# A change to a kernel

A Trainium2 kernel in Tile. Each change is traced through the code before it is run; then its result is given, and at the end why.

## The inputs

From the reference program:

~~~python
D_MODEL = 1024
BATCH = 1
SEQ = 256
DEPTH = 2
PLE_DIM = 256
HEAD_DIM = 64
DIFF_HEADS = 4
DSA_HEADS = 8
IDX_HEADS = 8
IDX_DIM = 64
TOPK_MAX = 256
N_GROUPS = 4
EXPERTS_PER_GROUP = 8
TOP_K_IN_GROUP = 2
D_EXPERT = 256
ROPE_THETA = 500000.0
ROT_DIM = HEAD_DIM // 4
Q_BLOCK = 128
LN_EPS = 1e-5
NEG_INF = -1e30
ALPHA = (2 * DEPTH) ** 0.25
BETA = (8 * DEPTH) ** -0.25
DIFF_WIDTH = DIFF_HEADS * 2 * HEAD_DIM
DSA_WIDTH = DSA_HEADS * HEAD_DIM
SPLIT_SIZES = (DIFF_WIDTH, DIFF_WIDTH, DIFF_WIDTH, DSA_WIDTH, DSA_WIDTH, DSA_WIDTH,
               IDX_HEADS * IDX_DIM, IDX_DIM, IDX_HEADS, D_MODEL, D_MODEL)
W_IN_COLS = sum(SPLIT_SIZES)
kernel_name = 'hybrid_diffattn_dsa_hiermoe_deepnorm'
_drawn_inputs = setup_inputs
def setup_inputs(seed: int = 0) -> dict:
    key = jax.random.key(seed)
    ks = jax.random.split(key, 24)
    L, D = DEPTH, D_MODEL
    G, E, F = N_GROUPS, EXPERTS_PER_GROUP, D_EXPERT
    nrm = lambda k, shape, scale: jax.random.normal(k, shape, jnp.float32) * scale
    return {
        'x': nrm(ks[0], (BATCH, SEQ, D), 1.0),
        'p': nrm(ks[1], (L, BATCH, SEQ, PLE_DIM), 1.0),
        'positions': jnp.broadcast_to(jnp.arange(SEQ, dtype=jnp.int32), (BATCH, SEQ)),
        'w_in': nrm(ks[2], (L, D, W_IN_COLS), D ** -0.5),
        'diff_lambda': nrm(ks[3], (L, 4, HEAD_DIM), 0.1),
        'diff_subln_g': 1.0 + nrm(ks[4], (L, 2 * HEAD_DIM), 0.01),
        'w_branch_diff': nrm(ks[5], (L, DIFF_WIDTH, D), DIFF_WIDTH ** -0.5),
        'w_branch_dsa': nrm(ks[6], (L, DSA_WIDTH, D), DSA_WIDTH ** -0.5),
        'w_out': nrm(ks[7], (L, D, D), BETA * D ** -0.5),
        'ln1_g': 1.0 + nrm(ks[8], (L, D), 0.01),
        'ln1_b': nrm(ks[9], (L, D), 0.01),
        'w_route_group': nrm(ks[10], (L, D, G), D ** -0.5),
        'b_route_group': nrm(ks[11], (L, G), 0.01),
        'w_route_expert': nrm(ks[12], (L, D, G * E), D ** -0.5),
        'b_route_expert': nrm(ks[13], (L, G * E), 0.01),
        'w_exp_gate': nrm(ks[14], (L, G, E, D, F), D ** -0.5),
        'w_exp_up': nrm(ks[15], (L, G, E, D, F), D ** -0.5),
        'w_exp_down': nrm(ks[16], (L, G, E, F, D), BETA * F ** -0.5),
        'w_ple': nrm(ks[17], (L, PLE_DIM, D), BETA * PLE_DIM ** -0.5),
        'w_ple_gate': nrm(ks[18], (L, D, D), D ** -0.5),
        'ln2_g': 1.0 + nrm(ks[19], (L, D), 0.01),
        'ln2_b': nrm(ks[20], (L, D), 0.01),
    }
def setup_inputs(seed=0):
    import zlib
    import numpy as np
    out = dict(_drawn_inputs(seed))
    spreads = {}
    factors = {'diff_lambda': 3.643,
     'diff_subln_g': 8.0,
     'ln1_g': 3.157,
     'ln1_b': 2.774,
     'b_route_group': 5.384,
     'b_route_expert': 6.103,
     'ln2_g': 3.479,
     'ln2_b': 3.238}
    for name, (base, spread) in spreads.items():
        noise = np.random.default_rng([zlib.crc32(name.encode()), seed]).standard_normal(out[name].shape)
        drawn = base * np.exp(spread * noise) if base else spread * noise
        out[name] = __import__('jax').numpy.asarray(drawn.astype(out[name].dtype))
    for name, factor in factors.items():
        out[name] = (out[name] * factor).astype(out[name].dtype)
    return out
~~~

## The kernel

This version passes the check below. Parts that the changes do not touch are left out, as marked.

~~~python
import math
from contextlib import ExitStack
import numpy as np
import concourse.bass as bass
import concourse.tile as tile
from concourse import mybir
from concourse.bass import ds
from concourse._compat import with_exitstack
F32 = mybir.dt.float32
F32R = mybir.dt.float32r
BF16 = mybir.dt.bfloat16
I32 = mybir.dt.int32
AF = mybir.ActivationFunctionType
OP = mybir.AluOpType
AX = mybir.AxisListType
PSUM = bass.MemoryType.PSUM
D = 1024
S = 256
DEPTH = 2
P = 128
KT = D // P
TT = S // P
HD = 64
ROT = 16
HALF = 8
THETA = 500000.0
TOPK = 64
NG, EPG = 4, 8
NE = NG * EPG
FE = 256
PLE = 256
EPS = 1e-5
NEG = -1e30
GONE = -3e38
TAKEN = -3.2e38
ALPHA = (2 * DEPTH) ** 0.25
FAR = 1000.0
NFIX = 6
NBIG = 12
SEC = ["iq", "sq", "sk", "sv", "dq", "dk", "dv", "ga0", "ga1", "gb0", "gb1"]
N_IN = 4 * len(SEC)
O_BR = N_IN
O_OUT = O_BR + 8
O_PLE = O_OUT + 8
O_PLG = O_PLE + 2
O_EXP = O_PLG + 8
N_SLOT = O_EXP + 6 * NE
class Arena:
    def __init__(self, n):
        self.n, self.clock, self.low = n, 0, n
        self.free_at = {b: b - n for b in range(n)}
    def take(self, load, young):
        assert self.free_at, "the arena is full"
        order = sorted(self.free_at, key=self.free_at.get)
        b = order[0] if load else order[max(0, len(order) - 1 - young)]
        del self.free_at[b]
        self.low = min(self.low, len(self.free_at))
        return b
    def give(self, b):
        self.clock += 1
        assert b not in self.free_at
        self.free_at[b] = self.clock
@with_exitstack
def tile_hybrid_trunk(ctx: ExitStack, tc: tile.TileContext, x_in, xT_in, pT_in, pos_in, ws, wik, wrt, lnv,
                      brt, lamv, sublnv, out, places=46, t2b=4, young=4, gsb=1, hTb=2, silb=2, nring=5, early=(4, 5, 6), nahead=4, apart=8, npre=36, wA=1, wB=1, wC=1, wD=1, wE=3, inorder=2, e0=3, e1=3,  nearly_=0, peng_=1, ifat=10, im=0, df=0, dh=15, nol=0, diag=1, rpool='0000', lastemb=1, lastat=6, pre_if=((0,4),(0,5)), engs=None, nemb=1, nwarm=9, nfine=2, nah=4, o1=False, o2=True, o3=True, o4=True, order2=True, pa=2, pb=7, f1=True):
    nc = tc.nc
    V, A, G = nc.vector, nc.scalar, nc.gpsimd
    class Tensor:
        last = None
        def matmul(self, *a, **k):
            self.last = nc.tensor.matmul(*a, **k)
        def transpose(self, *a, **k):
            self.last = nc.tensor.transpose(*a, **k)
    PE = Tensor()
    def behind(*instructions):
        c = ExitStack()
        for i in instructions:
            if i is not None:
                c.enter_context(tc.issue_after(i.ins))
        return c
    def in_turn():
        return tc.issue_after(PE.last.ins)
    cp = ctx.enter_context(tc.tile_pool(name="cp", bufs=1))
    wk = ctx.enter_context(tc.tile_pool(name="wk", bufs=2))
    ps = ctx.enter_context(tc.tile_pool(name="ps", bufs=4, space=PSUM))
    cnt = [0]
    def nm(s):
        cnt[0] += 1
        return f"{s}_{cnt[0]}"
    def acc():
        return ps.tile([P, 512], F32, tag="acc", bufs=4, name=nm("acc"))
    def bank():
        return ps.tile([P, 512], F32, tag="mm", bufs=4, name=nm("mm"))
    def wt(shape, dt, tag, bufs):
        return wk.tile(shape, dt, tag=tag, bufs=bufs, name=nm(tag))
    arena = Arena(places)
    class Held:
        def __init__(self, shape, dt=F32, load=False, place=None):
            self.b = arena.take(load, young) if place is None else place
            self.t = wk.tile([P, 1024], dt, tag=f"a{self.b}", bufs=1, name=nm("a"))
            if len(shape) == 2:
                names = "a b"
                self.v = self.t[:, :shape[0] * shape[1]].rearrange("p (a b) -> p a b", a=shape[0])
            else:
                self.v = self.t[:, :shape[0]]
        def free(self):
            arena.give(self.b)
    def free(*hs):
        for h in hs:
            h.free()
    def load(l, i, shape):
        r = Held(shape, load=True)
        nc.sync.dma_start(r.t, ws[l, i])
        return r
    class Split:
        def __init__(self, nb):
            self.hi = [Held([4, S], F32R) for _ in range(nb // 4)]
            self.lo = [Held([4, S], F32R) for _ in range(nb // 4)]
        def get(self, k, t):
            ts = slice(t * P, (t + 1) * P)
            return self.hi[k // 4].v[:, k % 4, ts], self.lo[k // 4].v[:, k % 4, ts]
        def put(self, q, t, src):
            ts = slice(t * P, (t + 1) * P)
            split(self.hi[q].v[:, :, ts], self.lo[q].v[:, :, ts], src)
        def free(self):
            free(*self.hi, *self.lo)
    def t2(shape, dt=F32):
        return wt(shape, dt, "t2", t2b)
    def bcast_load(src, offset, n, t):
        nc.sync.dma_start(t, bass.AP(tensor=src.tensor, offset=src.offset + offset, ap=[[0, P], [1, n]]))
    copied = [None, None]
    def split(hi, lo, src, eng=V):
        copied[0] = A.activation(hi, src, AF.Copy)
        copied[1] = eng.tensor_tensor(lo, src, hi, op=OP.subtract)
    if nwarm:
        z = t2([P, 512], BF16)
        V.memset(z, 0.0)
        b = bank()
        for _ in range(nwarm):
            PE.matmul(b, z[:, :P], z, start=True, stop=True)
        A.activation(wt([P, 1], F32, "one", 1), z[:, :1], AF.Sin)
    xT = Split(KT)
    ahead, ready = [], []
    nearly, peng = nearly_, peng_
    x0 = [Held([4, S]) for _ in range(2)]
    for k in range(0, KT, 2):
        w = Held([2, 512], load=True)
        ahead.append(w)
        step = 1 if k < nfine else 2
        for i in range(0, 2, step):
            c = slice(k % 4 + i, k % 4 + i + step)
# ... lines 152 to 157 left out
    identr = cp.tile([P, P], F32R, name="identr")
    ident = identr.bitcast(F32)
    identb = cp.tile([P, P], BF16, name="identb")
    trib = cp.tile([P, P], BF16, name="trib")
    onesb = cp.tile([P, P], BF16, name="onesb")
    cmb = cp.tile([P, P + S], BF16, name="cmb")
    iom = cp.tile([P, P], F32, name="iom")
    kbon = cp.tile([P, NE], F32, name="kbon")
    krank = cp.tile([P, NE], F32, name="krank")
    kid = cp.tile([P, 2], F32, name="kid")
    caps = cp.tile([1, NE], F32, name="caps")
    mhalf = cp.tile([P, 4], F32, name="mhalf")
    nlams = cp.tile([P, DEPTH], F32, name="nlams")
    cs = cp.tile([P, TT, HALF], F32, name="cs")
    sn = cp.tile([P, TT, HALF], F32, name="sn")
    def causal(t):
        return cmb[:, P * t:P * t + P * (t + 1)]
    def constants():
        posi = cp.tile([P, TT], I32, name="posi")
        A.dma_start(posi, pos_in)
        jp = t2([P, S], I32)
        G.iota(jp, pattern=[[1, S]], base=0, channel_multiplier=-1)
        jpf = t2([P, S])
        V.tensor_copy(jpf, jp)
        V.tensor_scalar(identr, jpf[:, :P], 0.0, None, op0=OP.is_equal)
# ... lines 183 to 185 left out
        for t in range(TT):
            V.tensor_scalar(causal(t), jpf[:, :P * (t + 1)], float(t * P), NEG, op0=OP.is_gt, op1=OP.mult)
        G.iota(iom, pattern=[[1, P]], base=-int(FAR), channel_multiplier=0, allow_small_or_imprecise_dtypes=True)
        G.iota(kbon, pattern=[[-1, NE]], base=NE - 1, channel_multiplier=0, allow_small_or_imprecise_dtypes=True)
        V.tensor_scalar(kbon[:, :NFIX], kbon[:, :NFIX], 1.0e6, None, op0=OP.add)
        G.iota(krank, pattern=[[1, NE]], base=0, channel_multiplier=0, allow_small_or_imprecise_dtypes=True)
        G.iota(kid[:, 0:1], pattern=[[0, 1]], base=0, channel_multiplier=1, allow_small_or_imprecise_dtypes=True)
        V.tensor_scalar(kid[:, 1:2], kid[:, 0:1], float(NFIX), 1.0e6, op0=OP.is_lt, op1=OP.mult)
        V.tensor_tensor(kid[:, 1:2], kid[:, 1:2], kid[:, 0:1], op=OP.subtract)
# ... lines 195 to 202 left out
        posf = cp.tile([P, TT], F32, name="posf")
# ... lines 204 to 217 left out
        PIF = 3.14159250259
# ... lines 219 to 226 left out
    def factors(lv):
        lp = t2([P, DEPTH, 2, HD])
        lvv = lv.v.rearrange("p (l a b d) -> p l a b d", l=DEPTH, a=2, b=2)
        le = wt([P, DEPTH, 2], F32, "le", 1)
        for l in range(DEPTH):
            V.tensor_tensor(lp[:, l], lvv[:, l, :, 0, :], lvv[:, l, :, 1, :], op=OP.mult)
        lv.free()
        V.tensor_reduce(le, lp, axis=AX.X, op=OP.add)
        A.activation(le, le, AF.Exp)
        V.tensor_tensor(nlams, le[:, :, 1], le[:, :, 0], op=OP.subtract)
        for l in range(DEPTH):
            V.tensor_scalar(nlams[:, l:l + 1], nlams[:, l:l + 1], -(0.8 - 0.6 * math.exp(-0.3 * l)), None, op0=OP.add)
    def mm3(o, xs, wh, wl, start, stop):
        PE.matmul(o, xs[0], wh, start=start, stop=False)
        PE.matmul(o, xs[0], wl, start=False, stop=False)
        PE.matmul(o, xs[1], wh, start=False, stop=stop)
    def parts(w, ring=None, eng=V, old=False):
        if ring:
            ring.append(ring.pop(0))
        r = Held([2, 512], F32R, load=old, place=ring[-1] if ring else None)
        split(r.v[:, 0, :], r.v[:, 1, :], w, eng)
        return r
    def proj(l, first, nk, xs, apart=0, ahead=(), ready=()):
        o = [acc() for _ in range(TT)]
        late = []
        def mm(t, kt, w):
            mm3(o[t], xs.get(kt, t), w.v[:, 0, :], w.v[:, 1, :], kt == 0, kt == nk - 1)
        for s in range(nk // 2):
# ... lines 255 to 270 left out
        for kt, w in late:
            mm(1, kt, w)
            w.free()
        return o
    def small_T(o, xs, kt, wh, wl):
        hi, lo = xs.hi[kt // 4].v[:, kt % 4, :], xs.lo[kt // 4].v[:, kt % 4, :]
        PE.matmul(o, wh, hi, start=kt == 0, stop=False)
        PE.matmul(o, wl, hi, start=False, stop=False)
        PE.matmul(o, wh, lo, start=False, stop=kt == KT - 1)
    def transpose4(src, xs, q, t):
        b = bank()
        for j in range(4):
            PE.transpose(b[:, j * P:(j + 1) * P], src[:, j * P:(j + 1) * P], ident)
        xs.put(q, t, b.rearrange("p (j q) -> p j q", j=4))
    def wide(i, l):
        r = Held([D])
        nc.sync.dma_start(r.v[0:1], lnv[l, i:i + 1])
        G.partition_broadcast(r.v, r.v[0:1])
        return r
    def halves(x):
        return [[x[t].v[:, h * 512:(h + 1) * 512] for h in range(2)] for t in range(TT)]
    class Norm:
        def __init__(self, z, y, g, b, done, resid=None):
            self.z, self.y, self.g, self.b, self.done, self.resid = z, y, g, b, done, resid
            self.st = wt([P, TT, 2, 6], F32, "st", 1)
            self.mv = wt([P, TT, 2], F32, "mv", 1)
            self.rs = wt([P, TT, 1], F32, "rs", 1)
        def stats(self, t):
            for h in range(2):
                if self.resid:
                    self.resid(t, h)
                V.bn_stats(self.st[:, t, h, :], self.z[t][h])
            V.bn_aggr(self.mv[:, t, :], self.st[:, t])
            V.tensor_scalar(self.rs[:, t], self.mv[:, t, 1:2], EPS, None, op0=OP.add)
            return G.tensor_tensor(self.rs[:, t], self.rs[:, t], mhalf[:, :1], op=OP.pow)
        def apply(self, t, ordered=False):
            i = None
            for h in range(2):
                c = slice(h * 512, (h + 1) * 512)
                y = self.y[t].v[:, c]
                with behind(i if ordered else None):
                    V.scalar_tensor_tensor(y, self.z[t][h], self.mv[:, t, 0:1], self.g[:, c], op0=OP.subtract, op1=OP.mult)
                i = V.scalar_tensor_tensor(y, y, self.rs[:, t], self.b[:, c], op0=OP.mult, op1=OP.add)
                self.done(t, h)
            return i
    def rope(q, nh, E):
        cb = cs[:, :, None, :].to_broadcast([P, TT, nh, HALF])
        sb = sn[:, :, None, :].to_broadcast([P, TT, nh, HALF])
        qa, qb = q[:, :, :, 0:HALF], q[:, :, :, HALF:ROT]
        r = t2([P, 4, TT, 8, HALF])
        E.tensor_tensor(r[:, 0, :, :nh], qa, cb, op=OP.mult)
        E.tensor_tensor(r[:, 1, :, :nh], qb, sb, op=OP.mult)
        E.tensor_tensor(r[:, 2, :, :nh], qb, cb, op=OP.mult)
        E.tensor_tensor(r[:, 3, :, :nh], qa, sb, op=OP.mult)
        E.tensor_tensor(qa, r[:, 0, :, :nh], r[:, 1, :, :nh], op=OP.subtract)
        E.tensor_tensor(qb, r[:, 2, :, :nh], r[:, 3, :, :nh], op=OP.add)
    def heads_T(o, scale, late=False):
        q, qT = Held([TT, 512]), Held([4, S])
        for t in range(TT):
            A.activation(q.v[:, t, :], o[t], AF.Copy)
        rope(q.v.rearrange("p t (h d) -> p t h d", d=HD), 8, V)
        def turned_():
            for t in range(TT):
                b = bank()
                for j in range(4):
                    PE.transpose(b[:, j * P:(j + 1) * P], q.v[:, t, j * P:(j + 1) * P], ident)
                A.activation(qT.v[:, :, t * P:(t + 1) * P], b.rearrange("p (j q) -> p j q", j=4), AF.Copy, scale=scale)
            q.free()
# ... lines 339 to 344 left out
    for l in range(DEPTH):
# ... lines 346 to 423 left out
        def softmax_rows(b, per, nk, sums):
            mx = wt([P, 4], F32, "mx", 4)
            V.tensor_reduce(mx[:, :per], b.rearrange("p (a k) -> p a k", k=nk), axis=AX.X, op=OP.max, negate=True)
            e = t2([P, 512])
            for i in range(per):
                A.activation(e[:, i * nk:(i + 1) * nk], b[:, i * nk:(i + 1) * nk], AF.Exp, bias=mx[:, i:i + 1],
                             accum_out=sums[i])
            return e
        def keys_first(e, n):
            b = bank()
            for j in range(n):
                PE.transpose(b[:, j * P:(j + 1) * P], e[:, j * P:(j + 1) * P], ident)
            eT = t2([P, 512])
            A.activation(eT[:, :n * P], b[:, :n * P], AF.Copy)
            return eT
        def projected_values(o):
            r = Held([TT, 512])
            for t in range(TT):
                A.activation(r.v[:, t, :], o[t], AF.Copy)
            return r
        def sparse(sq, sk, sv, ybT, t):
# ... lines 445 to 466 left out
        def diff(dq, dk, dv, yaT, t):
# ... lines 468 to 473 left out
            for j0 in range(0, 4, per):
                bb = scores(dq, dk, t, j0, per, causal(t)[:, t * P:] if diag else causal(t))
                e0 = softmax_rows(bb[0], per, nk, [s0[:, j0 + i:j0 + i + 1] for i in range(per)])
                e1 = softmax_rows(bb[1], per, nk, [s1[:, j0 + i:j0 + i + 1] for i in range(per)])
                js = slice(j0, j0 + per)
                V.reciprocal(cf[:, js], s1[:, js])
                V.scalar_tensor_tensor(cf[:, js], cf[:, js], nlam, s0[:, js], op0=OP.mult, op1=OP.mult)
                for i in range(per):
                    c = slice(i * nk, (i + 1) * nk)
                    V.scalar_tensor_tensor(e0[:, c], e1[:, c], cf[:, j0 + i:j0 + i + 1], e0[:, c], op0=OP.mult,
                                           op1=OP.add)
                eT = keys_first(e0, 4)
                for i in range(per):
                    h = j0 + i
# ... lines 488 to 491 left out
            V.reciprocal(s0, s0)
            y = t2([P, 512])
            yv = y.rearrange("p (h d) -> p h d", d=P)
            V.tensor_tensor(yv, ya.rearrange("p (h d) -> p h d", d=P), s0[:, :, None].to_broadcast([P, 4, P]),
                            op=OP.mult)
            y2 = t2([P, 512])
            V.tensor_tensor(y2, y, y, op=OP.mult)
            ms = wt([P, 4], F32, "ms", 2)
# ... lines 500 to 505 left out
        def gate(h, i):
            g = Held([TT, 512])
            o = proj(l, 28 + 8 * i + 4 * h, KT, xT)
            for t in range(TT):
                A.activation(g.v[:, t, :], o[t], AF.Sigmoid)
            return g
        qs = float(HD ** -0.5)
        index_key()
        def then(o, *qs):
            for q in qs:
                if hasattr(q, "later"):
                    with in_turn():
                        q.later()
            return o
        with behind(*(lasts if l and o4 else ())):
            o = proj(l, 4, KT, xT)
        sq = heads_T(o, qs, dh & 1)
        if im == 0: index_mask(iq, 0)
        if l == 0:
            lv = Held([DEPTH * 4 * HD])
            nc.sync.dma_start(lv.v, bass.AP(tensor=lamv.tensor, offset=lamv.offset, ap=[[0, P], [1, DEPTH * 4 * HD]]))
        sk = heads_T(then(proj(l, 8, KT, xT), sq), 1.0, dh & 2)
        if im >= 1: index_mask(iq, 0)
        if im <= 1: index_mask(iq, 1)
        sv = projected_values(then(proj(l, 12, KT, xT), sk))
        if im >= 2: index_mask(iq, 1)
        iq.free()
        dq = heads_T(proj(l, 16, KT, xT), qs, dh & 4)
        ybT = Split(4)
        if l == 0:
            with tc.issue_after(copied[0].ins):
                factors(lv)
        sparse(sq, sk, sv, ybT, 0)
        dk = heads_T(then(proj(l, 20, KT, xT), dq), 1.0, dh & 8)
        sparse(sq, sk, sv, ybT, 1)
        free(sq, sk, sv)
        dv = projected_values(then(proj(l, 24, KT, xT), dk))
        yaT = Split(4)
        sg = wt([P, P], F32, "sg", 1)
        bcast_load(sublnv, l * P, P, sg)
        V.tensor_scalar(sg, sg, 1.0 - (0.8 - 0.6 * math.exp(-0.3 * l)), None, op0=OP.mult)
        gates = [gate(0, 0)]
        later = [diff(dq, dk, dv, yaT, 0)]
        gates.append(gate(0, 1))
        later.append(diff(dq, dk, dv, yaT, 1))
        free(dq, dk, dv)
        br = wt([P, 36], F32, "br", 1)
        bcast_load(brt, l * 36, 36, br)
        pT = wt([P, 2, S], F32, "pT", 1)
        nc.sync.dma_start(pT, pT_in[l])
        if l == 0:
            x = [Held([D], load=True) for _ in range(TT)]
            for t in range(TT):
                nc.sync.dma_start(x[t].v, x_in[:, t, :])
        gates.append(gate(1, 0))
        later[0]()
        gates.append(gate(1, 1))
        later[1]()
        xT.free()
        mT = Split(KT)
        for h in range(2):
            o = proj(l, O_BR + 4 * h + 2, 4, ybT)
            ms = [t2([P, 512]) for _ in range(TT)]
            for t in range(TT):
                V.tensor_tensor(ms[t], o[t], gates[2 * h + 1].v[:, t, :], op=OP.mult)
            o = proj(l, O_BR + 4 * h, 4, yaT)
            for t in range(TT):
                m = t2([P, 512])
                V.tensor_tensor(m, o[t], gates[2 * h].v[:, t, :], op=OP.mult)
                V.tensor_tensor(m, m, ms[t], op=OP.add)
# ... lines 576 to 578 left out
        free(yaT, ybT)
        lng, lnb = wide(0, l), wide(1, l)
        wr36 = Held([KT, 36])
        nc.sync.dma_start(wr36.v, wrt[l])
        o = [None, None]
        for h in range(2):
            o[h] = proj(l, O_OUT + 4 * h, KT, mT, apart * h)
        mT.free()
        for b in ring:
            arena.give(b)
        one = wt([P, 1], F32, "one", 1)
        A.activation(one, gates[3].v[:, 1, 0:1], AF.Exp)
        free(*gates[2:])
        def add_mix(t, h):
            xv = x[t].v[:, h * 512:(h + 1) * 512]
            V.scalar_tensor_tensor(xv, xv, ALPHA, o[h][t], op0=OP.mult, op1=OP.add)
        wple = {}
        class Embed:
            def __init__(self, q):
                self.q = q
                self.w = [load(l, O_PLG + 2 * q + k4, [4, 256]) for k4 in range(2)]
                if q % 2 == 0:
                    wple[q // 2] = load(l, O_PLE + q // 2, [4, 256])
            def run(self, t):
                self.products(t)
                self.gate()
                self.add(t)
            def products(self, t, some=range(KT + 2)):
                q, ts = self.q, slice(t * P, (t + 1) * P)
                if 0 in some:
                    self.b = bank()
                b = self.b
                for k in some:
                    if k < KT:
                        PE.matmul(b[:, :256], xtT[k // 4].v[:, k % 4, ts], self.w[k // 4].v[:, k % 4, :], start=k == 0,
                                  stop=False)
                    else:
                        PE.matmul(b[:, 256:], pT[:, k - KT, ts], wple[q // 2].v[:, 2 * (q % 2) + k - KT, :], start=False,
                                  stop=k == KT + 1)
            def gate(self):
                b = self.b
                g = wt([P, 256], F32, "sil", silb)
                A.activation(g, b[:, :256], AF.Sigmoid)
                V.tensor_tensor(g, g, b[:, 256:], op=OP.mult)
                e = t2([P, 2, 256], F32R)
                split(e[:, 0, :], e[:, 1, :], g)
                self.e = e
            def add(self, t):
                q, e = self.q, self.e
                yq = ya[t][q // 2][:, (q % 2) * 256:(q % 2 + 1) * 256]
                for i in range(2):
                    PE.matmul(yq, identr, e[:, i, :], start=False, stop=False)
                if t == TT - 1:
                    free(*self.w)
                    if q % 2:
                        wple[q // 2].free()
        xtT = [Held([4, S]) for _ in range(2)]
        logits = bank()
        ya = [[acc() for _ in range(2)] for _ in range(TT)]
        alphai = wt([P, 2 * P], F32, "hT", hTb)[:, :P]
        V.tensor_scalar(alphai, ident, ALPHA, None, op0=OP.mult)
        emb = {0: Embed(0)}
        def turn(t, h):
            b = bank()
            for j in range(4):
                PE.transpose(b[:, j * P:(j + 1) * P], x[t].v[:, h * 512 + j * P:h * 512 + (j + 1) * P], ident)
            A.activation(xtT[h].v[:, :, t * P:(t + 1) * P], b.rearrange("p (j q) -> p j q", j=4), AF.Copy)
        def route(t, some=range(KT)):
            for k in some:
                PE.matmul(logits[:, t * 36:(t + 1) * 36], xtT[k // 4].v[:, k % 4, t * P:(t + 1) * P], wr36.v[:, k, :],
                          start=k == 0, stop=k == KT - 1)
        def residual(t, h):
            PE.matmul(ya[t][h], alphai, x[t].v[:, h * 512:(h + 1) * 512], start=True, stop=False)
        def normed(t, h):
            if t == 0:
                turn(t, h)
            elif h == 0:
                for f in (lambda: residual(0, 0), lambda: route(0), lambda: emb[0].products(0, range(0, wA)),
                          lambda: turn(1, 0)):
                    with in_turn():
                        f()
            else:
                for f in (lambda: emb[0].products(0, range(wA, wB)), lambda: turn(1, 1), lambda: route(1, range(4)),
                          lambda: emb[0].products(0, range(wB, wC)), lambda: route(1, range(4, KT)),
                          lambda: residual(0, 1), lambda: residual(1, 0), lambda: residual(1, 1)):
                    with in_turn():
                        f()
                if wD > wC:
                    with in_turn():
                        emb[0].products(0, range(wC, wD))
        norm = Norm(halves(x), x, lng.v, lnb.v, normed, add_mix)
        for t in range(TT):
            norm.stats(t)
            norm.apply(t, o1 and t == 1)
        free(lng, lnb, wr36)
        lv = logits[:, :TT * 36].rearrange("p (t n) -> p t n", t=TT)
# ... lines 675 to 707 left out
        mk32 = wt([P, TT, NG, EPG], BF16, "mk32", 1)
        V.tensor_tensor(mk32, two[:, :, None, :].to_broadcast([P, TT, NG, EPG]), ohb, op=OP.mult)
        mkf = mk32.rearrange("p t g e -> p t (g e)")
        cw = wt([P, TT, NE], F32, "cw", 1)
        posm = wt([P, TT, NE], F32, "posm", 1)
        def places_of(b, mask, cols):
            n = cols.stop - cols.start
            PE.matmul(b[:, 0:n], trib, mask[:, 0, :], start=True, stop=True)
            PE.matmul(b[:, n:2 * n], onesb, mask[:, 0, :], start=True, stop=False)
            PE.matmul(b[:, n:2 * n], trib, mask[:, 1, :], start=False, stop=True)
            V.scalar_tensor_tensor(posm[:, :, cols], mask, -FAR, b[:, :2 * n].rearrange("p (t e) -> p t e", t=TT),
                                   op0=OP.mult, op1=OP.add)
        groups = [(r, 2) for r in range(0, NFIX, 2)] + [(r, 4) for r in range(NBIG, NE, 4)] + \
            [(r, 2) for r in range(NFIX, NBIG, 2)]
        def gather(gs, xg, halves=(0, 1)):
            for k4 in halves:
                b = bank()
                for k in range(4):
                    ks = slice((4 * k4 + k) * P, (4 * k4 + k + 1) * P)
                    for t in range(TT):
                        PE.matmul(b[:, k * P:(k + 1) * P], x[t].v[:, ks], gs[:, t, :], start=t == 0, stop=t == TT - 1)
                A.activation(xg.v[:, 4 * k4:4 * k4 + 4, :], b.rearrange("p (k s) -> p k s", k=4), AF.Copy)
        def ways(gs, weights, sT):
            n = weights.shape[-1]
            b = bank()
            for t in range(TT):
                PE.transpose(b[:, t * P:(t + 1) * P], gs[:, t, :], ident)
            for t in range(TT):
                PE.matmul(b[:, 2 * P:2 * P + n], gs[:, t, :], weights[:, t, :], start=t == 0, stop=t == TT - 1)
            V.tensor_copy(sT, b[:, :2 * P].rearrange("p (t q) -> p t q", t=TT))
            return b[:, 2 * P:2 * P + n]
        marked = [None]
        def marks_of(gi):
            r0, n = groups[gi]
            w = P // n
            gs = wt([P, TT, P], F32, "gs", gsb)
            marked[0] = V.tensor_tensor(gs.rearrange("p t (e s) -> p t e s", e=n),
                            iom[:, None, None, :w].to_broadcast([P, TT, n, w]),
                            posm[:, :, r0:r0 + n, None].to_broadcast([P, TT, n, w]), op=OP.is_equal)
            return gs
        def ways_of(gi, gs):
            r0, n = groups[gi]
            w = P // n
            sT = wt([P, TT, P], F32R, "sT", 2)
            bw = ways(gs, cw[:, :, r0:r0 + n], sT)
            wsl = wt([P, 1], F32, "wsl", 3)
            for i in range(n):
                V.tensor_copy(wsl[i * w:(i + 1) * w], bw[i * w:(i + 1) * w, i:i + 1])
            return sT, wsl
        def slots_of(gi):
            gs, xg = marks_of(gi), Held([KT, P])
            gather(gs, xg)
            return xg, *ways_of(gi, gs)
        b = bank()
        places = bank()
        with in_turn():
            for t in range(TT):
                PE.matmul(b[:NE, 0:NE], onesb[:, :NE], mkf[:, t, :], start=t == 0, stop=t == TT - 1)
            for t in range(TT):
                PE.matmul(b[:NE, NE:NE + 2], mkf[:, t, :], onesb[:, :2], start=t == 0, stop=t == TT - 1)
        with in_turn():
            places_of(places, mkf[:, :, :NFIX], slice(0, NFIX))
        gs = marks_of(0)
        with tc.issue_after(marked[0].ins):
            e8 = wt([P, TT, 8], F32, "e8", 1)
            V.tensor_scalar(mxr[:, 2, :], m8[:, :, 0], -1.0, None, op0=OP.mult)
            for t in range(TT):
                A.activation(e8[:, t, :], el[:, t, :], AF.Exp, bias=mxr[:, 2, t:t + 1])
            w8 = wt([P, TT, EPG], F32, "w8", 1)
            V.tensor_tensor(w8, e8, two, op=OP.mult)
            V.tensor_reduce(mxr[:, 3, :], w8, axis=AX.X, op=OP.add)
            V.tensor_tensor(mxr[:, 3, :], mxr[:, 3, :], mxr[:, 1, :], op=OP.mult)
            V.reciprocal(mxr[:, 3, :], mxr[:, 3, :])
            comb = wt([P, TT, NG, EPG], F32, "el4", 1)
            for t in range(TT):
                V.scalar_tensor_tensor(comb[:, t], w8[:, t, None, :].to_broadcast([P, NG, EPG]), mxr[:, 3, t:t + 1],
                                       ohb[:, t], op0=OP.mult, op1=OP.mult)
            cbf = comb.rearrange("p t g e -> p t (g e)")
            first = Held([KT, P])
            key = wt([NE, NE], F32, "key", 1)
            V.scalar_tensor_tensor(key, b[:NE, 0:NE], float(NE), kbon[:NE], op0=OP.mult, op1=OP.add)
            kcol = wt([NE, 3], F32, "kcol", 1)
            V.tensor_copy(kcol[:, 0:1], b[:NE, NE:NE + 1])
            V.scalar_tensor_tensor(kcol[:, 1:2], kcol[:, 0:1], float(NE), kid[:NE, 1:2], op0=OP.mult, op1=OP.add)
            V.tensor_scalar(key, key, kcol[:, 1:2], None, op0=OP.is_gt)
            V.tensor_reduce(kcol[:, 2:3], key, axis=AX.X, op=OP.add)
            perm = wt([NE, NE], F32, "key", 1)
            V.tensor_scalar(perm, krank[:NE], kcol[:, 2:3], None, op0=OP.is_equal)
            V.tensor_copy(cw[:, :, :NFIX], cbf[:, :, :NFIX])
        with in_turn():
            emb[0].products(0, range(wD, wE))
        with in_turn():
            gather(gs, first, (0,))
        b = bank()
        with in_turn():
            PE.matmul(b[0:1, 2 * NE:3 * NE], kid[:NE, 0:1], perm, start=True, stop=True)
            PE.matmul(b[0:1, 3 * NE:4 * NE], kcol[:, 0:1], perm, start=True, stop=True)
        ids = wt([1, NE], I32, "ids", 1)
        V.tensor_copy(ids, b[0:1, 2 * NE:3 * NE])
        over = wt([NE, NE], F32, "over", 1)[0:1]
        V.tensor_tensor(over, b[0:1, 3 * NE:4 * NE], caps, op=OP.subtract)
        with in_turn():
            b2 = bank()
            for t in range(TT):
                PE.transpose(b2[:NE, t * P:(t + 1) * P], cbf[:, t, :], ident)
            combT = wt([P, S], F32, "hT", hTb)[:NE]
            A.activation(combT, b2[:NE, :S], AF.Copy)
        cmx = wt([1, 1], F32, "cmx", 1)
        V.tensor_reduce(cmx, over, axis=AX.X, op=OP.max)
# ... lines 817 to 820 left out
        def between():
            with in_turn():
                gather(gs, first, (1,))
            with in_turn():
                for t in range(TT):
                    PE.matmul(b[:, t * NE:(t + 1) * NE], combT[:, t * P:(t + 1) * P], perm, start=True, stop=True)
            with in_turn():
                r = ways_of(0, gs)
            ranked = wt([P, TT, NG, EPG], F32, "el4", 1).rearrange("p t g e -> p t (g e)")
            V.tensor_copy(ranked, b[:, :2 * NE].rearrange("p (t e) -> p t e", t=TT))
# ... lines 831 to 834 left out
        def fetch(gi, j):
            r0, n = groups[gi]
            if r0 >= NFIX and gi not in ranks:
                ranks[gi] = [nc.sync.value_load(ids[0:1, r0 + i:r0 + i + 1], min_val=0, max_val=NE - 1)
                             for i in range(n)]
            fetched[gi, j] = [Held([2, 512], load=True) for _ in range(n)]
            for i in range(n):
                if r0 < NFIX:
                    src = ws[l, O_EXP + 6 * (r0 + i) + j]
                else:
                    src = ws[l, ds(O_EXP + 6 * ranks[gi][i] + j, 1)].rearrange("o p n -> (o p) n")
                nc.sync.dma_start(fetched[gi, j][i].t, src)
        def weights_of(gi, js):
            for j in js:
                if (gi, j) not in fetched:
                    fetch(gi, j)
            return [fetched.pop((gi, j)) for j in js]
        def hidden_act(gu, wsl, sil):
            A.activation(sil, gu[:, :FE], AF.Sigmoid)
            V.scalar_tensor_tensor(sil, sil, wsl, gu[:, :FE], op0=OP.mult, op1=OP.mult)
            V.tensor_tensor(sil, sil, gu[:, FE:], op=OP.mult)
            return sil
        def turned(sil):
            b = bank()
            for f in range(2):
                PE.transpose(b[:, f * P:(f + 1) * P], sil[:, f * P:(f + 1) * P], ident)
            hT = wt([P, 2 * P], F32, "hT", hTb).rearrange("p (f s) -> p f s", f=2)
            A.activation(hT, b[:, :2 * P].rearrange("p (f s) -> p f s", f=2), AF.Copy)
            return hT
        def halves_of(yp):
            y = t2([P, 512], F32R), t2([P, 512], F32R)
            split(*y, yp)
            return y
        def combine(y, sT, h, t, stop=False):
            PE.matmul(ya[t][h], sT[:, t, :], y[0], start=False, stop=False)
            PE.matmul(ya[t][h], sT[:, t, :], y[1], start=False, stop=stop)
        def rest(r, start, chunks):
            er = nc.sync.value_load(ids[0:1, ds(r, 1)], min_val=0, max_val=NE - 1)
            def weights(j):
                w = Held([2, 512])
                nc.sync.dma_start(w.t, ws[l, ds(O_EXP + 6 * er + j, 1)].rearrange("o p n -> (o p) n"))
                return w
            pe_ = wt([P, TT, 1], F32, "pe", 1)
            V.tensor_copy(pe_, posm[:, :, ds(r, 1)])
            ce = wt([P, TT, 1], F32, "ce", 1)
            V.tensor_copy(ce, cw[:, :, ds(r, 1)])
            for c in range(chunks):
                g1 = wt([P, TT, P], F32, "gs", gsb)
                for t in range(TT):
                    V.tensor_scalar(g1[:, t, :], iom, float(start + P * c), pe_[:, t, :], op0=OP.add, op1=OP.is_equal)
                xg = Held([KT, P])
                gather(g1, xg)
                sT = t2([P, TT, P], F32R)
                bw = ways(g1, ce, sT)
                wsl = wt([P, 1], F32, "wsl", 3)
                V.tensor_copy(wsl, bw)
                gu = bank()
                for j in range(4):
                    w = weights(j)
                    for k in range(2):
                        kt = 2 * j + k
                        PE.matmul(gu, xg.v[:, kt, :], w.v[:, k, :], start=kt == 0, stop=kt == KT - 1)
                    w.free()
                xg.free()
                hT = turned(hidden_act(gu, wsl, t2([P, FE])))
                yp = [bank() for _ in range(2)]
                for f in range(2):
                    w = weights(4 + f)
                    for h in range(2):
                        PE.matmul(yp[h], hT[:, f, :], w.v[:, h, :], start=f == 0, stop=f == 1)
                    w.free()
                for h in range(2):
                    y = halves_of(yp[h])
                    for t in range(TT):
                        combine(y, sT, h, t)
        for i in range(npre // 2):
            fetch(i // 6, i % 6)
        for q in range(1, 1 + nemb):
            emb[q] = Embed(q)
        def front(gi, xg, sT, wsl, between=None):
            r0, n = groups[gi]
            w = P // n
            sl = [slice(i * w, (i + 1) * w) for i in range(n)]
            wr = weights_of(gi, range(4))
            gu = bank()
            for kt in range(KT):
                for i in range(n):
                    PE.matmul(gu[sl[i], :], xg.v[:, kt, sl[i]],
                              wr[kt // 2][i].v[:, kt % 2, :], start=kt == 0, stop=kt == KT - 1)
                if kt % 2:
                    free(*wr[kt // 2])
                if kt == KT // 2 - 1 and between:
                    sT, wsl = between()
            xg.free()
            return hidden_act(gu, wsl, wt([P, FE], F32, "sil", silb)), sT
        def back(gi, sil, sT):
            ysplit.clear()
            ysplits.clear()
            r0, n = groups[gi]
            w = P // n
            sl = [slice(i * w, (i + 1) * w) for i in range(n)]
            wr = weights_of(gi, range(4, 6))
            if gi == last and l < DEPTH - 1:
                ahead.extend(load(l + 1, i, [2, 512]) for i in range(len(ahead), KT // 2))
                ready.extend(parts(r.v[:, k, :], eng=G) for r in ahead[:nearly] for k in range(2))
            hT = turned(sil)
            ys = []
            for h in range(2):
                yp = bank()
                for f in range(2):
                    for i in range(n):
                        PE.matmul(yp[sl[i], :], hT[:, f, sl[i]], wr[f][i].v[:, h, :], start=f == 0, stop=f == 1)
                y = halves_of(yp)
                ysplits.append(copied[0])
                ysplit.append(copied[1])
                ys.append(y)
                for t in range(TT):
                    if gi < last:
                        combine(y, sT, h, t)
            free(*wr[0], *wr[1])
            return ys
        last = len(groups) - 1
        ysplit, ysplits, powers = [], [], []
        with in_turn():
            held = front(0, first, None, None, between)
        others = bank()
        with in_turn():
            places_of(others, mks[:, :, NFIX:], slice(NFIX, NE))
        for gi in range(len(groups)):
            if gi == e1:
                emb[0].products(0, range(wE, KT + 2))
                emb[0].gate()
                emb[0].add(0)
            if gi == e0:
                emb[0].run(1)
            if gi in early:
                q = 1 + early.index(gi)
                if q not in emb:
                    emb[q] = Embed(q)
                emb[q].run(0)
                if q < 3:
                    emb[q].run(1)
            if gi == ifat:
                for i, j in pre_if:
                    fetch(gi + i, j)
                if l < DEPTH - 1:
                    ahead.extend(load(l + 1, i, [2, 512]) for i in range(nah))
                most = nc.values_load(cmi[0:1, 0:1], min_val=0, max_val=S)
                with tc.If(most > 0):
                    with tc.For_i(0, NBIG, 1) as r:
                        rest(r, 64, 2)
                    with tc.For_i(NBIG, NE, 1) as r:
                        rest(r, 32, 1)
            after = front(gi + 1, *slots_of(gi + 1)) if gi + 1 < len(groups) else None
            if gi == lastat and (l == DEPTH - 1 or lastemb == 2):
                emb[3].run(1)
            ys, sT = back(gi, *held), held[1]
            held = after
            if gi == last - 1:
                lng, lnb = wide(2, l), wide(3, l)
                xn = [Held([D]) for _ in range(TT)]
                if l < DEPTH - 1:
                    xT = Split(KT)
        free(*xtT)
        def finish(t, h):
            c = slice(h * 512, (h + 1) * 512)
            if l < DEPTH - 1:
                transpose4(xn[t].v[:, c], xT, h, t)
            else:
                nc.sync.dma_start(out[:, t, c], xn[t].v[:, c])
        norm = Norm(ya, xn, lng.v, lnb.v, finish)
        ends = []
        for t in range(TT):
            if t == 1 and l < DEPTH - 1 and lastemb < 2:
                with behind(ends[0] if f1 else None):
                    emb[3].gate()
                emb[3].add(1)
            for h in range(2):
                combine(ys[h], sT, h, t, True)
            if t == 0 and l < DEPTH - 1 and lastemb < 2:
                emb[3].products(1)
            with behind((ysplit[1] if o3 else None) if t == 0 else (copied[1] if order2 else None)):
                power = norm.stats(t)
            ends.append(power)
            ends[t:] = [norm.apply(t, o2)]
            powers.append(power)
        lasts = copied[:]
        if l < DEPTH - 1:
            for k in range(KT):
                with behind(ysplits[min(k, 1)], powers[0] if k >= pa else None, powers[1] if k >= pb else None):
                    ready.append(parts(ahead[k // 2].v[:, k % 2, :], eng=G, old=True))
            free(*ahead)
        free(lng, lnb, *x)
# ... lines 1028 to 1038 left out
    def rows(w):
        return w.reshape(-1, 2, P, w.shape[-1]).transpose(0, 2, 1, 3).reshape(-1, P, 1024)
# ... lines 1041 to 1052 left out
        gu = e[:, :4].reshape(NE, 4, P, 2, 2, FE)
# ... lines 1054 to 1071 left out
def kernel(**inputs):
# ... lines 1073 to 1078 left out
    args = [nc.dram_tensor(n, a.shape, _mybir.dt.from_np(a.dtype), kind="ExternalInput").ap() for n, a in arrays.items()]
    o = nc.dram_tensor("out", (P, TT, D), _mybir.dt.float32, kind="ExternalOutput").ap()
# ... lines 1081 to 1086 left out
~~~

## The check

Each version is built for the chip and then run in the instruction-level simulator with its race detector on. The run must end, and the outputs must be finite and agree with the reference within bounds. A version can fail by a data race, a semaphore race, a deadlock, NaN or inf, wrong values, a read of memory that it has not written, or a refusal by the build. The simulator fills memory that was never written with NaN and refuses most reads of bytes that still belong to an earlier tile. Tile gives a tile its slot at its first write; tiles of one tag take their slots in the order in which the code first writes them, while other ready work may be reordered; a deadlock over slots is found when the kernel is built. The race detector takes semaphore waits and drains, with what follows from them, as order. Queue order serves between TensorE's matmuls and transposes, except in the row-tile case below; on another engine it does not order a compute instruction's write after an earlier compute instruction's read, whatever the distance. It also counts as data races, when nothing orders them, two engines on one PSUM bank and 32-partition quadrant, reads included; two matmuls from different row tiles of one tiling mode into one bank and quadrant; and two Pool instructions in which different Q7 cores both read or both write the same 16 partitions, the cores being counted from each operand's start partition. A wait on an engine's compute instruction covers its earlier compute instructions. Most reads of SBUF or PSUM bytes last written under another tensor's name are refused, padding included.

## Change 1, to the kernel above

~~~diff
--- before.py
+++ after.py
@@ -551,7 +551,7 @@
         free(dq, dk, dv)
         br = wt([P, 36], F32, "br", 1)
         bcast_load(brt, l * 36, 36, br)
-        pT = wt([P, 2, S], F32, "pT", 1)
+        pT = t2([P, 2, S])
         nc.sync.dma_start(pT, pT_in[l])
         if l == 0:
             x = [Held([D], load=True) for _ in range(TT)]
@@ -884,7 +884,7 @@
                     V.tensor_scalar(g1[:, t, :], iom, float(start + P * c), pe_[:, t, :], op0=OP.add, op1=OP.is_equal)
                 xg = Held([KT, P])
                 gather(g1, xg)
-                sT = t2([P, TT, P], F32R)
+                sT = wt([P, TT, P], F32R, "sT", 2)
                 bw = ways(g1, ce, sT)
                 wsl = wt([P, 1], F32, "wsl", 3)
                 V.tensor_copy(wsl, bw)
@@ -896,7 +896,7 @@
                         PE.matmul(gu, xg.v[:, kt, :], w.v[:, k, :], start=kt == 0, stop=kt == KT - 1)
                     w.free()
                 xg.free()
-                hT = turned(hidden_act(gu, wsl, t2([P, FE])))
+                hT = turned(hidden_act(gu, wsl, wt([P, FE], F32, "sil", silb)))
                 yp = [bank() for _ in range(2)]
                 for f in range(2):
                     w = weights(4 + f)
~~~

### Trace

1. Hunks in order.
- Hunk 1: `pT` moves from its own tag (bufs 1) to `t2([P, 2, S])`, tag "t2", four slots (`t2b=4`), F32.
- Hunk 2: `sT` in `rest` moves from "t2" to "sT", two slots, F32R, same shape.
- Hunk 3: the activation buffer in `rest` moves from "t2" to "sil", two slots, [P, 256] F32.

2. Sizes. `pT` takes 2*256*4 = 2048 bytes, the same as `t2([P, 512])`, so the t2 slot does not grow. `sT` takes 2*128*4 = 1024 bytes, as in `ways_of`. The "sil" tile takes 1024 bytes, as in `front`. SBUF shrinks by the old `pT` tag, 2 KiB per partition.

3. Lifetime of `pT`. It is written by `nc.sync.dma_start(pT, pT_in[l])` and read by `PE.matmul(b[:, 256:], pT[:, k - KT, ts], ...)` in `products`. In layer 1 the last read is `emb[3].run(1)` at gi 6. In layer 0 it is `emb[3].products(1)` in the final loop. One t2 slot is pinned, which leaves three for everything in between. Slots come from a free pool, so a long holder does not stop the others from cycling.

4. Can `pT` get a slot? Its first write follows those of `diff` for t=1, whose return closures may still hold a `y` each (partly left out). Two such tiles plus `pT` make three of four, and `y2` dies at its reduction. The slot is found.

5. Mixing: `ms[0]`, `ms[1]`, `m` and `pT` fill four. The second `m` waits for the first, or for `ms[0]`, which the add for t=0 finishes reading. The consumer of `m` is left out, but `ms[0]` is free after `V.tensor_tensor(m, m, ms[t], op=OP.add)`. This closes without depending on the missing lines. Routing lines 675 to 707 are left out and stay an unseen part of the count.

6. Ordinary groups: `back` makes `y` for h=0 (two slots) and then the hi of h=1 (the third). The lo waits for `combine(y, sT, 0, t)`, issued for gi < last before h=1. Those matmuls need only h=0 data and `sT`. `gate` takes one slot for `e`, freed by the matching `add`; its write precedes the later `y` tiles in code. No cycle.

7. Last group, layer 0. `back` skips `combine`, so four tiles y00, y01, y10, y11 are wanted while `pT` is live: five against four. Is this a deadlock? y00, y01, y10 take the three free slots, and y11 waits. `combine(ys[1], sT, 1, 0, True)` waits for y11. `emb[3].products(1)` is written later, but it reads only `xtT`, `emb[3].w`, `wple` and `pT`, and writes a new "mm" bank. Its predecessor in that tag, the second `yp`, is filled from `hT` and weights and needs no t2 slot. Four mm slots hold that `yp` and the new bank. The `behind` edges cover `gate` and `norm.stats`, not `products(1)`. It is ready work and may go ahead, releasing `pT`. The two `combine(ys[0], ...)` calls on `ya[0][0]` and `ya[1][0]` are likewise ready and release y00 and y01. Two exits exist.

8. Next, `emb[3].gate()` wants `e`. With y11 placed, `combine(ys[0], sT, 0, 1, True)` frees y00; it writes `ya[1][0]`, while `emb[3].add(1)` writes `ya[1][1]`, so no data edge forces it behind `add`. `gate` also follows `ends[0]`, which needs y11 and the t=0 combines, all obtainable.

9. `rest` under `If` at gi 10. "sT": `held` keeps group 10's tile and group 9's was consumed by `back(9)`, leaving one slot. Chunk 0's `sT` ends with its last `combine`; chunk 1's write in `ways` waits for it, and nothing in chunk 0 needs chunk 1. "sil": `held` keeps one; the other ends at the transposes in `turned`. The t2 demand is now four `y` tiles over three slots. `combine` for h=0 comes before h=1, so y hi and lo recycle inside the body.

10. Orders and names. Each read of `pT` has its DMA as writer under that name; all 2*256 columns are filled. In `rest`, `V.tensor_copy(sT, ...)` writes all of `sT`, and the Sigmoid writes all 256 columns of sil first. A DMA into a reused t2 slot follows the release of the old tile by Tile's semaphores. A DMA's completion count signals landed data only at the full 16 (the Trainium skill, DMA: Bandwidth & Descriptors); Tile generates that wait.

11. Operands: F32 `pT` against F32 weights is unchanged, as is F32R `sT` against F32R `y`. Engines and partitions stay the same, and no PSUM tile changes.

12. Weighing: no certain fault appears. The riskiest access is y11's write in layer 0's last group, closed by the ready `emb[3].products(1)` and `combine(ys[0], sT, 0, 1, True)`. The residual risk is a slot deadlock, there or in left-out t2 users. A pass is forecast.

Verdict before the run: it passes the check (chance of passing: 73 in 100).

### Result

The version deadlocked.

~~~text
DeadlockException: Deadlock detected!
Tile a_1137_5499 (needed by I-5500, InstDMACopy from kernel.py::113) is waiting for a slot of tag 'a36' of pool 'wk' (bufs=1); all of that tag's slots are held by a_280_1500.
Tile a_1140_5519 (needed by I-5520, InstDMACopy from kernel.py::113) is waiting for a slot of tag 'a10' of pool 'wk' (bufs=1); all of that tag's slots are held by a_281_1501.
Tile sT_861_4145 (needed by I-4095, BassTileConditionalBlock from kernel.py::983) is waiting for a slot of tag 'sT' of pool 'wk' (bufs=2); only 1 of that tag's slots is held (by sT_814_3949), but this control-flow block can't start until as many are free as its body uses.
Tile a_1030_4961 (needed by I-4962, InstDMACopy from kernel.py::113) is waiting for a slot of tag 'a29' of pool 'wk' (bufs=1); all of that tag's slots are held by a_847_4065.
Tile a_1033_4981 (needed by I-4982, InstDMACopy from kernel.py::113) is waiting for a slot of tag 'a9' of pool 'wk' (bufs=1); all of that tag's slots are held by a_848_4066.
Tile a_1036_5001 (needed by I-5002, InstDMACopy from kernel.py::113) is waiting for a slot of tag 'a0' of pool 'wk' (bufs=1); all of that tag's slots are held by a_849_4069.
Tile a_1044_5038 (needed by I-5039, InstDMACopy from kernel.py::113) is waiting for a slot of tag 'a26' of pool 'wk' (bufs=1); all of that tag's slots are held by a_850_4070.
Tile a_1047_5058 (needed by I-5059, InstDMACopy from kernel.py::113) is waiting for a slot of tag 'a19' of pool 'wk' (bufs=1); all of that tag's slots are held by a_394_2082.
Tile a_1050_5078 (needed by I-5079, InstDMACopy from kernel.py::113) is waiting for a slot of tag 'a22' of pool 'wk' (bufs=1); all of that tag's slots are held by a_395_2083.
Tile a_1081_5235 (needed by I-5236, InstDMACopy from kernel.py::113) is waiting for a slot of tag 'a4' of pool 'wk' (bufs=1); all of that tag's slots are held by 
  line 1081, in kernel: with _tile.TileContext(nc) as tc:
~~~

## Trying a fix

The `sT` line of the message names the block at line 983, the `If`: one of two slots is held, by sT_814_3949, and the block needs more than the free one. Step 9 let chunks recycle that slot, but a block must find all its slots free before it starts. `held` carries `sT` and `sil` over the `If` to `back(gi, *held)`, so no wait inside the body helps. Hunk 2 set it off; hunk 3 makes the same slip in "sil". The a-tag lines are likely loads stuck behind the block. Hunk 1 hides another pin: in layer 0 `emb[3].products(1)` reads `pT` after the `If`, leaving three t2 slots where four `y` tiles may be wanted. With these slot counts a repair must keep `held` and `pT` out of the body's tags. Returning both temporaries to t2 and using `lastemb=2`, which ends `pT` at gi 6, keeps the saved 2 KiB.

~~~diff
--- before.py
+++ after.py
@@ -63,5 +63,5 @@
 @with_exitstack
 def tile_hybrid_trunk(ctx: ExitStack, tc: tile.TileContext, x_in, xT_in, pT_in, pos_in, ws, wik, wrt, lnv,
-                      brt, lamv, sublnv, out, places=46, t2b=4, young=4, gsb=1, hTb=2, silb=2, nring=5, early=(4, 5, 6), nahead=4, apart=8, npre=36, wA=1, wB=1, wC=1, wD=1, wE=3, inorder=2, e0=3, e1=3,  nearly_=0, peng_=1, ifat=10, im=0, df=0, dh=15, nol=0, diag=1, rpool='0000', lastemb=1, lastat=6, pre_if=((0,4),(0,5)), engs=None, nemb=1, nwarm=9, nfine=2, nah=4, o1=False, o2=True, o3=True, o4=True, order2=True, pa=2, pb=7, f1=True):
+                      brt, lamv, sublnv, out, places=46, t2b=4, young=4, gsb=1, hTb=2, silb=2, nring=5, early=(4, 5, 6), nahead=4, apart=8, npre=36, wA=1, wB=1, wC=1, wD=1, wE=3, inorder=2, e0=3, e1=3,  nearly_=0, peng_=1, ifat=10, im=0, df=0, dh=15, nol=0, diag=1, rpool='0000', lastemb=2, lastat=6, pre_if=((0,4),(0,5)), engs=None, nemb=1, nwarm=9, nfine=2, nah=4, o1=False, o2=True, o3=True, o4=True, order2=True, pa=2, pb=7, f1=True):
     nc = tc.nc
     V, A, G = nc.vector, nc.scalar, nc.gpsimd
@@ -885,5 +885,5 @@
                 xg = Held([KT, P])
                 gather(g1, xg)
-                sT = wt([P, TT, P], F32R, "sT", 2)
+                sT = t2([P, TT, P], F32R)
                 bw = ways(g1, ce, sT)
                 wsl = wt([P, 1], F32, "wsl", 3)
@@ -897,5 +897,5 @@
                     w.free()
                 xg.free()
-                hT = turned(hidden_act(gu, wsl, wt([P, FE], F32, "sil", silb)))
+                hT = turned(hidden_act(gu, wsl, t2([P, FE])))
                 yp = [bank() for _ in range(2)]
                 for f in range(2):
~~~

The body again asks only t2 for these temporaries, and with `pT` finished at gi 6 in both layers all four t2 slots can be free at the `If`, as in the passing kernel. Layer 0 now uses the `emb[3].run(1)` path that layer 1 already takes. New risks are a different order of arena places, a different fp32 summation order in layer 0, and the left-out t2 users beside a live `pT`. Each looks small, so a pass is expected. Chance of passing: 84 in 100.

The patched version passed the check.

The run confirms the patched version as a whole, though not on a chip. It cures the fault: the held `sT` and `sil` no longer share a tag with the body. Hunks 2 and 3 are given up, and the second half of `emb[3]` moves out of layer 0's final loop to gi 6. `pT` stays in t2, which the body also uses, so the try's demand that `pT` be kept out of the body's tags was too strict: it is enough that its last read comes before the block. That "sil" and `pT` would each have stopped the block was not run alone, so neither is proven.

## Why change 1 failed

A conditional block is admitted only when as many slots are free as the tiles made in its body use; the message gives that rule for `sT`. The body calls `rest(r, 64, 2)` and `rest(r, 32, 1)`, which make three `sT` tiles one after another. With one of the two slots free the message still refuses the block, so the body is counted as using both.

A held tile cannot leave first. `groups` has eleven entries, so group 10 is the last and `back` skips its `combine`. Its `sT` is last read by `combine(ys[h], sT, h, t, True)` in the final loop, which adds into `ya`, and the block's own `combine` writes `ya` too. The block waits for the slot and the slot for the block.

Before the change, the body's `sT` and its activation buffer drew on t2, where group 10 holds nothing over the block, and `pT` had a tag of its own. By the same rule the "sil" tile and layer 0's `pT` are likely pins as well (not run alone).

On a chip. The build stops while the instructions are being ordered, so no program exists and nothing reaches a chip.

The trace in hindsight. Step 9 went wrong. It counted correctly that `held` keeps group 10's tile and leaves one "sT" slot, then let chunk 1 wait for chunk 0 inside the body: "nothing in chunk 0 needs chunk 1". It assumed without checking that slots are handed out while the body runs.

The same step's "sil" and "t2 demand is now four `y` tiles over three slots" rest on that assumption, and step 3 had already stated that `pT` lives to the final loop in layer 0. Step 3's closing remark that "a long holder does not stop the others from cycling" does not carry over to a block's admission. Step 12 therefore placed the riskiest point at y11's write in the last group, instead of at the conditional block that comes before it in the same iteration.

To carry over. When a tile made inside a conditional block or its loops is moved to a tag shared with the code around it, count the slots the whole body uses against those still held at its start. Tiles whose last readers come after the block, and depend on it, count as held.
